# A change to a kernel

A Trainium2 kernel in Tile for eight cores. Each change is traced through the code before it is run; then its result is given, and at the end why.

## The inputs

From the reference program:

~~~python
D_MODEL = 1024
BATCH = 1
SEQ = 512
DEPTH = 1
N_META = 16
EPS = 1e-6
ATT_HEADS = 8
ATT_HEAD_DIM = 64
ATT_WIDTH = ATT_HEADS * ATT_HEAD_DIM
Q_BLOCK = 128
HGRN_HEADS = 8
HGRN_K = 128
HGRN_V = 128
HGRN_KEY_WIDTH = HGRN_HEADS * HGRN_K
HGRN_WIDTH = HGRN_HEADS * HGRN_V
HGRN_CHUNK = 64
N_GROUPS = 4
EXPERTS_PER_GROUP = 8
N_EXPERTS = N_GROUPS * EXPERTS_PER_GROUP
TOP_K = 2
EXPERT_FF = 512
MOE_BLOCK = 128
IN_SIZES = (ATT_WIDTH, ATT_WIDTH, ATT_WIDTH, ATT_HEADS, HGRN_KEY_WIDTH, HGRN_KEY_WIDTH, HGRN_WIDTH, HGRN_WIDTH, D_MODEL, D_MODEL)
IN_WIDTH = sum(IN_SIZES)
kernel_name = 'hybrid_fox_hgrn2_hier_moe_block'
_drawn_inputs = setup_float32
def setup_float32(seed: int = 0) -> dict:
    key = jax.random.key(0)
    ks = jax.random.split(key, 18)
    n = jax.random.normal
    f32 = jnp.float32
    return {
        'x': n(ks[0], (BATCH, SEQ, D_MODEL), f32),
        'meta_tokens': n(ks[1], (N_META, D_MODEL), f32),
        'norm_mix_w': 1.0 + 0.02 * n(ks[2], (DEPTH, D_MODEL), f32),
        'w_in': n(ks[3], (DEPTH, D_MODEL, IN_WIDTH), f32) * D_MODEL ** -0.5,
        'attn_forget_b': 3.0 + 0.5 * n(ks[4], (DEPTH, ATT_HEADS), f32),
        'hgrn_lb_logits': 0.1 * n(ks[5], (DEPTH + 1, HGRN_KEY_WIDTH), f32),
        'hgrn_norm_w': 1.0 + 0.02 * n(ks[6], (DEPTH, HGRN_V), f32),
        'w_attn_out': n(ks[7], (DEPTH, ATT_WIDTH, D_MODEL), f32) * ATT_WIDTH ** -0.5,
        'w_hgrn_out': n(ks[8], (DEPTH, HGRN_WIDTH, D_MODEL), f32) * HGRN_WIDTH ** -0.5,
        'w_o': n(ks[9], (DEPTH, D_MODEL, D_MODEL), f32) * D_MODEL ** -0.5,
        'norm_ffn_w': 1.0 + 0.02 * n(ks[10], (DEPTH, D_MODEL), f32),
        'w_router_group': n(ks[11], (DEPTH, D_MODEL, N_GROUPS), f32) * D_MODEL ** -0.5,
        'b_router_group': 0.01 * n(ks[12], (DEPTH, N_GROUPS), f32),
        'w_router_expert': n(ks[13], (DEPTH, D_MODEL, N_EXPERTS), f32) * D_MODEL ** -0.5,
        'b_router_expert': 0.01 * n(ks[14], (DEPTH, N_EXPERTS), f32),
        'w_expert_in': n(ks[15], (DEPTH, N_EXPERTS, D_MODEL, 2 * EXPERT_FF), f32) * D_MODEL ** -0.5,
        'w_expert_out': n(ks[16], (DEPTH, N_EXPERTS, EXPERT_FF, D_MODEL), f32) * EXPERT_FF ** -0.5,
        'norm_final_w': 1.0 + 0.02 * n(ks[17], (D_MODEL,), f32),
    }
def setup_float32(seed=0):
    import zlib
    import numpy as np
    out = dict(_drawn_inputs(seed))
    spreads = {}
    factors = {'norm_mix_w': 2.969,
     'hgrn_norm_w': 16.431,
     'b_router_group': 26.597,
     'b_router_expert': 27.175,
     'norm_final_w': 8.239,
     'norm_ffn_w': 5.762}
    for name, (base, spread) in spreads.items():
        noise = np.random.default_rng([zlib.crc32(name.encode()), seed]).standard_normal(out[name].shape)
        drawn = base * np.exp(spread * noise) if base else spread * noise
        out[name] = jnp.asarray(drawn.astype(out[name].dtype))
    for name, factor in factors.items():
        out[name] = (out[name] * factor).astype(out[name].dtype)
    return out
def setup_inputs():
    return {k: jnp.asarray(v).astype(jnp.bfloat16) for k, v in setup_float32(0).items()}
~~~

## The kernel

This version passes the check below. Parts that the changes do not touch are left out, as marked.

~~~python
import contextlib
import concourse.bass as bass
import concourse.tile as tile
from concourse import mybir
F32 = mybir.dt.float32
BF = mybir.dt.bfloat16
FH = mybir.dt.float16
ALU = mybir.AluOpType
AF = mybir.ActivationFunctionType
AX = mybir.AxisListType
EPS = 1e-6
GROUPS = [list(range(8))]
R8 = ("core_a", "core_b", "hbm")
def input_shard_spec():
    return {}
def kernel(tc, ins, outs):
    nc = tc.nc
    V, S, P, T, Y = nc.vector, nc.scalar, nc.gpsimd, nc.tensor, nc.sync
    out = outs[0]
    with (
        tc.sbuf_pool(name="sb", bufs=1) as sb,
        tc.sbuf_pool(name="ov", bufs=1) as ov,
# ... lines 23 to 25 left out
    ):
        pools = [es.enter_context(tc.psum_pool(name="ps", bufs=2))]
        def bank(dt=F32, name="b", tag="t"):
            return pools[-1].tile([128, 512 if dt == F32 else 1024], dt, tag=tag, name=name)
        def st(shape, dt=F32, name=None):
            return sb.tile(shape, dt, name=name)
        K = 1024
        def ot(off, shape, dt, name):
            return ov.tile(shape, dt, name=name, offset=off)
        def tt(name):
            return tp.tile([128, 528], F32, tag="T", name=name)
        S.add_instruction(mybir.InstLoadActFuncSet(name=nc.get_next_instruction_name(), act_func_set_id=6, ins=[], outs=[]))
# ... lines 38 to 42 left out
        def xload(qd):
            cs_ = slice(qd * 256, qd * 256 + 256)
            Y.dma_start(out=xt[:, :, cs_], in_=x[0, :, cs_].rearrange("(j p) c -> p j c", p=128))
# ... lines 46 to 48 left out
        S.dma_start(out=rows[0:8, :], in_=ins["norm_mix_w"][0, :].rearrange("(a p) -> a p", a=8))
        S.dma_start(out=xm[:], in_=ins["meta_tokens"][:, :])
        S.dma_start(out=rows[8:16, :], in_=ins["norm_ffn_w"][0, :].rearrange("(a p) -> a p", a=8))
        S.dma_start(out=rows[16:17, :], in_=ins["hgrn_norm_w"][:, :])
        S.dma_start(out=rows[17:19, :], in_=ins["hgrn_lb_logits"][:, bass.ds(pid * 128, 128)])
        w_in = ins["w_in"]
        wi = ot(48 * K, [128, 8, 961], BF, "wi")
        def wload(dst, base, n):
            Y.dma_start(
                out=wi[:, :, dst : dst + n],
                in_=w_in[0, :, bass.ds(pid * n + base, n)].rearrange("(k p) c -> p k c", p=128),
            )
# ... lines 61 to 74 left out
        P.tensor_copy(out=bff[:], in_=bfb[:])
        xown = st([128, 512], BF, "xown")
        for hf in range(2):
            Y.dma_start(out=xown[hf * 64 : hf * 64 + 64, :], in_=x[0, bass.ds(pid * 64, 64), hf * 512 : hf * 512 + 512])
        wat = ot(0, [128, 8, 1024], BF, "wat")
        for hf in range(2):
# ... lines 81 to 83 left out
        wo = ot(32 * K, [128, 8, 1024], BF, "wo")
# ... lines 85 to 94 left out
        for hf in range(2):
# ... lines 96 to 98 left out
        def piece(e, i):
            if i < 2:
                Y.dma_start(out=we1[e][:, i * 4 : i * 4 + 4], in_=ins["w_expert_in"][0, bass.ds(pid + 8 * e, 1), i * 512 : i * 512 + 512].rearrange("e (k p) c -> p (e k) c", p=128))
            else:
                Y.dma_start(out=we2[e][:], in_=ins["w_expert_out"][0, bass.ds(pid + 8 * e, 1)].rearrange("e (k p) c -> p (e k) c", p=128))
        def late(parts, gate):
            for e, i in parts:
                t = we2[e] if i == 2 else we1[e]
                a = i * 4 if i < 2 else 0
                P.tensor_copy(out=t[0:1, a, 0:1], in_=gate)
                piece(e, i)
# ... lines 110 to 118 left out
        mhalf = st([128, 1], F32, "mhalf")
# ... lines 120 to 122 left out
        identf = st([128, 128], F32, "identf")
        P.affine_select(identf[:], zf[:], pattern=[[-1, 128]], compare_op=ALU.not_equal, fill=1.0, base=0, channel_multiplier=1)
        identb = st([128, 128], BF, "identb")
        P.tensor_copy(out=identb[:], in_=identf[:])
        identh = st([128, 128], FH, "identh")
        P.tensor_copy(out=identh[:], in_=identf[:])
# ... lines 129 to 133 left out
        for hf in range(2):
# ... lines 135 to 141 left out
        pair = st([128, 2, 64], F32, "pair")
        for hf in range(2):
# ... lines 144 to 147 left out
        for hf in range(2):
# ... lines 149 to 152 left out
        iot = st([128, 64], BF, "iot")
        P.iota(iot[:], pattern=[[1, 64]], base=0, channel_multiplier=0, allow_small_or_imprecise_dtypes=True)
        man = es.enter_context(tc.manual_schedule(engines={mybir.EngineType.PE, mybir.EngineType.Activation, mybir.EngineType.DVE}))
        def B(i, dt=F32, name="b"):
            return pools[-1].tile([128, 512 if dt == F32 else 1024], dt, tag=f"B{i}", name=name, bufs=1)
# ... lines 158 to 175 left out
        V.tensor_copy(out=cols[:, 0:8], in_=pc[:, 0:8])
# ... lines 177 to 180 left out
        HP = (hh, hl)
        def trans(k):
            pt = B((3, 4, 6, 7, 2)[k % 5], BF, "pt")
            ks = slice(k * 128, k * 128 + 128)
            for j in range(4):
                T.transpose(pt[:, j * 128 : j * 128 + 128], xt[:, j, ks], identb[:])
            S.activation(hh[:, k, 0:512], pt[:, 0:512], AF.Copy, scale=cols[:, k : k + 1])
            V.scalar_tensor_tensor(hl[:, k, 0:512], pt[:, 0:512], cols[:, k : k + 1], hh[:, k, 0:512], ALU.mult, ALU.subtract)
        rst = st([128, 5], F32, "rst")
        pmx = B(5, BF, "pmx")
        def proj(i, c0, name):
            b = B(i, F32, name)
            def part(k0, k1):
                for k in range(k0, k1):
                    for i, h in enumerate(HP):
                        T.matmul(b[:], wi[:, k, c0 : c0 + 128], h[:, k, 0:512], start=(k == 0 and i == 0), stop=(k == 7 and i == 1), skip_group_check=True)
            return b, part
        def kstep(k):
            for i in range(2):
                T.matmul(fh[:], wi[:, k, 128:256], HP[i][:, k, 0:512], start=(k == 0 and i == 0), stop=(k == 7 and i == 1), skip_group_check=True)
# ... lines 201 to 222 left out
        V.tensor_tensor(out=xms[:], in0=pmx[:, 0:128].rearrange("p (k c) -> p k c", k=8), in1=cols[:, 0:8].unsqueeze(2).to_broadcast([128, 8, 16]), op=ALU.mult)
        V.tensor_copy(out=hh[:, :, 512:528], in_=xms[:])
        V.tensor_copy(out=cols[:, 8:19], in_=pmx[:, 264:275])
        V.tensor_tensor(out=hl[:, :, 512:528], in0=xms[:], in1=hh[:, :, 512:528], op=ALU.subtract)
# ... lines 227 to 235 left out
        V.tensor_tensor(out=dl[:], in0=cols[:, 18:19], in1=cols[:, 17:18], op=ALU.subtract)
# ... lines 237 to 241 left out
        wrp = st([128, 8, 36], F32, "wrp")
        P.tensor_tensor(out=wrp[:], in0=wr[:], in1=cols[:, 8:16].unsqueeze(2).to_broadcast([128, 8, 36]), op=ALU.mult)
# ... lines 244 to 263 left out
        def pv(j):
            n = 128 if j < 4 else 16
            b = pvb[j] = B(vbank[j], F32, f"pv{j}")
            for k in range(8):
                for i, h in enumerate(HP):
                    T.matmul(b[0:n, 0:193], h[:, k, j * 128 : j * 128 + n], wi[:, k, 384:577], start=(k == 0 and i == 0), stop=(k == 7 and i == 1))
        def pv_ev(j):
            n = 128 if j < 4 else 16
            b = pvb[j]
            S.activation(vv[0:n, j], b[0:n, 0:64], AF.Copy, scale=rst[0:n, j : j + 1])
            S.activation(vi[0:n, j], b[0:n, 64:192], AF.Copy, scale=rst[0:n, j : j + 1])
            V.tensor_scalar(zfa[0:n, j : j + 1], b[0:n, 192:193], rst[0:n, j : j + 1], bff[0:n], ALU.mult, ALU.add)
        zfh = tt("zfh")
        V.tensor_tensor(out=zfh[:, 0:512], in0=fh[:], in1=rbc[:, 0:512], op=ALU.mult)
        V.tensor_tensor(out=zfh[:, 512:528], in0=pmt[:, 0:16], in1=rbc[:, 512:528], op=ALU.mult)
# ... lines 279 to 296 left out
        V.tensor_tensor(out=db[:, 0:512].rearrange("p (n c) -> p n c", c=64), in0=bv, in1=bv[:, :, 31:32].to_broadcast([128, 8, 64]), op=ALU.subtract)
        V.tensor_tensor(out=db[:, 512:528], in0=bb[:, 512:528], in1=bb[:, 519:520].to_broadcast([128, 16]), op=ALU.subtract)
        V.tensor_scalar(db[:], db[:], 80.0, -80.0, ALU.min, ALU.max)
        V.tensor_tensor(out=qa[0:64, :], in0=qk[0:64, :], in1=rbc[0:64, 0:512], op=ALU.mult)
        ki = tt("ki")
        S.activation(ki[:], db[:], AF.Exp, scale=-1.0)
        e1 = tt("e1")[:, 0:512]
        S.activation(e1[:], db[:, 0:512], AF.Exp)
        V.tensor_copy(out=cs[:, 0, 0:8], in_=bv[:, :, 31])
        V.tensor_copy(out=cs[:, 0, 8:9], in_=bb[:, 519:520])
        V.tensor_copy(out=cs[:, 1, 0:8], in_=bv[:, :, 63])
        V.tensor_copy(out=cs[:, 1, 8:9], in_=bb[:, 527:528])
        V.tensor_tensor(out=cs[:, 1], in0=cs[:, 1], in1=cs[:, 0], op=ALU.subtract)
        V.tensor_tensor(out=ki[:], in0=ki[:], in1=kh[:], op=ALU.mult)
        V.tensor_tensor(out=cs[:, 2, 0:7], in0=cs[:, 1, 0:7], in1=cs[:, 0, 1:8], op=ALU.add)
        V.tensor_tensor(out=cs[:, 2, 8:9], in0=cs[:, 1, 8:9], in1=cs[:, 0, 0:1], op=ALU.add)
        S.activation(cs[:, 2, :], cs[:, 2, :], AF.Exp)
        for j in (2, 3):
            pv_ev(j)
        la = st([128, 5], F32, "la")
        ab = st([128, 5], F32, "ab")
        V.tensor_tensor(out=ka[0:64, 0:512], in0=qk[64:128, :], in1=rbc[64:128, 0:512], op=ALU.mult)
        V.tensor_tensor(out=ka[0:64, 512:528], in0=pmt[64:128, 16:32], in1=rbc[64:128, 512:528], op=ALU.mult)
        V.scalar_tensor_tensor(ab[:], zfa[:], -1.0, zfa[:], ALU.mult, ALU.max)
        S.activation(ab[:], ab[:], AF.Exp, scale=-1.0)
        S.activation(ab[:], ab[:], AF.Ln, bias=1.0)
        V.scalar_tensor_tensor(la[:], zfa[:], 0.0, ab[:], ALU.min, ALU.subtract)
        V.tensor_scalar(la[:], la[:], -8.0, None, ALU.mult)
        V.scalar_tensor_tensor(e1[:], rbc[:, 0:512], 128.0 ** -0.5, e1[:], ALU.mult, ALU.mult)
        qh_part(0, 4)
        kit = ot(85 * K, [128, 5, 128], F32, "kit")
        pk = B(3, F32, "pk")
        for j in range(4):
            T.transpose(pk[:, j * 128 : j * 128 + 128], ki[:, j * 128 : j * 128 + 128], identf[:])
        pkm = B(4, F32, "pkm")
        T.transpose(pkm[0:16, 0:128], ki[:, 512:528], identf[:])
        S.copy(kit[0:16, 4], pkm[0:16, 0:128])
        S.copy(kit[:, 0:4], pk[:].rearrange("p (j c) -> p j c", j=4))
        qh_part(4, 6)
        prow = B(6, F32, "prow")
        prw2 = B(5, F32, "prw2")
        T.matmul(prw2[64:65, 0:16], la[0:16, 4:5], identf[0:16, 0:16], start=True, stop=True)
        for j in range(4):
            T.matmul(prow[64:65, j * 128 : j * 128 + 128], la[:, j : j + 1], identf[:], start=True, stop=True)
        qh_part(6, 8)
        V.tensor_tensor_scan(ka[64:65, 512:528], of[64:65, 0:16], prw2[64:65, 0:16], 0.0, ALU.mult, ALU.add)
        V.tensor_tensor_scan(ka[64:65, 0:512], of[64:65, 0:1].to_broadcast([1, 512]), prow[64:65, :], ka[64:65, 527:528], ALU.mult, ALU.add)
        st_sc = ot(92 * K, [128, 8, 128], F32, "st_sc")
        uu = ot(96 * K, [128, 7, 128], F32, "uu")
        pm = B(4, F32, "pm")
        T.matmul(pm[:, 0:128], kit[0:16, 4], vi[0:16, 4], start=True, stop=True)
        S.activation(st_sc[:, 0], pm[:, 0:128], AF.Copy, scale=cs[:, 2, 8:9])
        pkv = [B(7, F32, "pkv0"), B(2, F32, "pkv1")]
        for j in range(4):
# ... lines 351 to 354 left out
        pg, g_part = proj(1, 577, "pg")
        qi = tt("qi")[:, 0:512]
        V.tensor_tensor(out=qi[:], in0=qh[:], in1=e1[:], op=ALU.mult)
        sc = ot(100 * K, [128, 4, 2, 64], F32, "sc")
        P.memset(sc[:], 0.0)
        def state(n):
            pv_ = pkv[n % 2][:, (n // 2) * 128 : (n // 2) * 128 + 128]
            if n == 0:
                V.tensor_tensor(out=uu[:, 0], in0=st_sc[:, 0], in1=pv_, op=ALU.add)
            else:
                V.scalar_tensor_tensor(uu[:, n], uu[:, n - 1], cs[:, 2, n - 1 : n], pv_, ALU.mult, ALU.add)
            S.activation(st_sc[:, n + 1], uu[:, n], AF.Copy, scale=cs[:, 2, n : n + 1])
        def scmask():
            for hf in range(2):
                sl = slice(hf * 64, hf * 64 + 64)
                V.tensor_tensor(out=sc[sl, :, hf, :], in0=psc[sl, 0:256].rearrange("p (j c) -> p j c", j=4), in1=hmask[sl, :].unsqueeze(1).to_broadcast([64, 4, 64]), op=ALU.mult)
        send = st([128, 8, 3, 64], BF, "send")
        recv = st([128, 8, 3, 64], BF, "recv")
# ... lines 373 to 375 left out
        A = {}
        def a_scores(i):
            w = 128 * (i + 1)
            qs_ = qa[:, i * 128 : i * 128 + 128]
            b = B(sbank[i], F32, f"sco{i}")
            bm = b[:, w : w + 16] if i < 3 else B(5, F32, "scm")[:, 0:16]
            T.matmul(b[:, 0:w], qs_, ka[:, 0:w], start=True, stop=False)
            T.matmul(b[:, w - 128 : w], identb[:], negm[:], start=False, stop=True)
            T.matmul(bm, qs_, ka[:, 512:528], start=True, stop=True)
            A[i] = dict(b=b, bm=bm, w=w)
        def a_max(i):
            a = A[i]
            mx = a["mx"] = st([128, 1], F32, f"mx{i}")
            if i < 3:
                V.tensor_reduce(mx[:], a["b"][:, 0 : a["w"] + 16], AX.X, ALU.max)
                V.tensor_scalar(mx[:], mx[:], -0.125, None, ALU.mult)
            else:
                mm = st([128, 1], F32, "mm")
                V.tensor_reduce(mm[:], a["bm"], AX.X, ALU.max)
                V.tensor_reduce(mx[:], a["b"][:], AX.X, ALU.max)
                V.tensor_scalar(mx[:], mx[:], mm[:], -0.125, ALU.max, ALU.mult)
        def a_exp(i):
            a = A[i]
            b, bm, w, mx = a["b"], a["bm"], a["w"], a["mx"]
            sm = a["sm"] = st([128, 2], F32, f"sm{i}")
            pp = a["pp"] = tp.tile([128, 528], FH, tag="pp", name=f"pp{i}", bufs=4)
            if i < 3:
                S.activation(pp[:, 0 : w + 16], b[:, 0 : w + 16], AF.Exp, scale=0.125, bias=mx[:], accum_out=sm[:, 0:1])
            else:
                S.activation(pp[:, 0:w], b[:, 0:w], AF.Exp, scale=0.125, bias=mx[:], accum_out=sm[:, 0:1])
                S.activation(pp[:, w : w + 16], bm, AF.Exp, scale=0.125, bias=mx[:], accum_out=sm[:, 1:2])
        def a_norm(i):
            a = A[i]
            w, sm, pp = a["w"], a["sm"], a["pp"]
            rs = st([128, 1], F32, f"rs{i}")
            if i < 3:
                V.reciprocal(rs[:], sm[:, 0:1])
            else:
                V.tensor_tensor(out=rs[:], in0=sm[:, 0:1], in1=sm[:, 1:2], op=ALU.add)
                V.reciprocal(rs[:], rs[:])
            V.tensor_scalar(pp[:, 0 : w + 16], pp[:, 0 : w + 16], rs[:], None, ALU.mult)
        def a_trans(i):
            a = A[i]
            w, pp = a["w"], a["pp"]
            ptp = B(pbank[i], FH, f"ptp{i}")
            for j in range(i + 1):
                T.transpose(ptp[:, j * 128 : j * 128 + 128], pp[:, j * 128 : j * 128 + 128], identh[:])
            T.transpose(ptp[0:16, 512:640], pp[:, w : w + 16], identh[:])
            pT = a["pT"] = tp.tile([128, 5, 128], FH, tag="pT", name=f"pT{i}", bufs=2)
            V.tensor_copy(out=pT[:, 0 : i + 1], in_=ptp[:, 0:w].rearrange("p (j c) -> p j c", c=128))
            S.copy(pT[0:16, 4], ptp[0:16, 512:640])
        def a_out(i):
            pT = A[i]["pT"]
            poa = A[i]["po"] = B(obank[i], F32, f"poa{i}")
            for j in range(i + 1):
                T.matmul(poa[0:64, 0:128], vv[:, j], pT[:, j], start=(j == 0), stop=False)
            T.matmul(poa[0:64, 0:128], vv[0:16, 4], pT[0:16, 4], start=False, stop=True)
        def a_send(i):
            pav = A[i]["po"][0:64, 0:128].rearrange("p (s c) -> p s c", c=64)
            S.copy(send[0:64, 2 * i : 2 * i + 2, 2, :], pav)
            V.tensor_tensor(out=send[64:128, 2 * i : 2 * i + 2, 2, :], in0=pav, in1=send[0:64, 2 * i : 2 * i + 2, 2, :], op=ALU.subtract)
        a_scores(0)
        psc = B(5, F32, "psc")
# ... lines 439 to 465 left out
        def hgrn_out(js):
            for j in js:
                T.matmul(po[:, j * 128 : j * 128 + 128], vi[:, j], sc[:, j].rearrange("p a c -> p (a c)"), start=True, stop=False)
                for hf in range(2):
                    n = 2 * j + hf
                    T.matmul(po[:, n * 64 : n * 64 + 64], st_sc[:, n], qi[:, n * 64 : n * 64 + 64], start=False, stop=(hf == 1))
# ... lines 472 to 480 left out
        a_send(0)
        gz = tt("gz")[:, 0:512]
        V.tensor_tensor(out=gz[:], in0=pg[:], in1=rbc[:, 0:512], op=ALU.mult)
        S.activation(gz[:], gz[:], AF.Exp, scale=-1.0)
        hgrn_out((2, 3))
        V.tensor_scalar(gz[:], gz[:], 1e18, 1.0, ALU.min, ALU.add)
        S.activation(gz[:], gz[:], AF.Ln)
        S.activation(gz[:], gz[:], AF.Exp, scale=-1.0)
        ga, ga_part = proj(1, 705, "ga")
        osq = ot(102 * K, [128, 512], BF, "osq")
        S.activation(osq[:], po[:], AF.Square)
        a_trans(3)
        a_out(2)
# ... lines 494 to 496 left out
        T.matmul(pms[:], o128[:], osq[:], start=True, stop=True)
        ors = tt("ors")[:, 0:512]
        S.activation(ors[:], pms[:], AF.Ln, bias=epsc[:])
        S.activation(ors[:], ors[:], AF.Exp, scale=-0.5)
        og = tt("og")[:, 0:512]
        V.scalar_tensor_tensor(og[:], po[:], cols[:, 16:17], gz[:], ALU.mult, ALU.mult)
        a_out(3)
# ... lines 504 to 506 left out
        V.tensor_tensor(out=og[:], in0=og[:], in1=ors[:], op=ALU.mult)
        ohv = og[:].rearrange("p (s c) -> p s c", c=64)
        S.copy(send[:, :, 0, :], ohv)
        V.tensor_tensor(out=send[:, :, 1, :], in0=ohv, in1=send[:, :, 0, :], op=ALU.subtract)
        with tc.collective(replica_groups=GROUPS, shared_outs=[recv[:]], sems=1) as cc:
            (r,) = cc.sems
# ... lines 513 to 525 left out
        for gi, b in ((0, ga), (1, gb)):
            gt = tt(f"gt{gi}")[:, 0:512]
            V.tensor_tensor(out=gt[:], in0=b[:], in1=rbc[:, 0:512], op=ALU.mult)
            S.activation(gt[:], gt[:], AF.Tanh, scale=0.5)
            V.tensor_scalar(gsend[:, :, gi, :], gt[:].rearrange("p (s c) -> p s c", c=64), 0.5, 0.5, ALU.mult, ALU.add)
        with tc.collective(replica_groups=GROUPS, shared_outs=[grecv[:]], sems=1) as cc:
            (r,) = cc.sems
            inc = cc.remote_dma_broadcast_einops(grecv[:], gsend[:], remote_sem=r, rearrange="R p S a f -> S p R a f")
            cc.wait_inc(r, inc, acquire=[grecv[:]])
        es.close()
        pools.append(es2.enter_context(tc.psum_pool(name="ps2", bufs=4, reuse_waits="tile")))
        es2.enter_context(tc.manual_schedule(engines={mybir.EngineType.PE}))
        def X(dt=F32, name="x"):
            return bank(dt, name, "x")
        def Z(dt=F32, name="z"):
            return bank(dt, name, "z")
        late([(2, i) for i in range(3)], grecv[0:1, 0, 0, 0:1])
        mixh = st([128, 8, 64], BF, "mixh")
        mixl = st([128, 8, 64], BF, "mixl")
        for q in range(2):
            ya = X(F32, "ya")
            yh = X(F32, "yh")
            for mi in range(4):
                m_ = q * 4 + mi
                ms = slice(m_ * 128, m_ * 128 + 128)
                for h in range(8):
                    T.matmul(ya[:, mi * 64 : mi * 64 + 64], wat[:, h, ms], recv[:, h, 2, :], start=(h == 0), stop=(h == 7))
            for mi in range(4):
                m_ = q * 4 + mi
                ms = slice(m_ * 128, m_ * 128 + 128)
                for h in range(8):
                    for a in range(2):
                        T.matmul(yh[:, mi * 64 : mi * 64 + 64], whg[:, h, ms], recv[:, h, a, :], start=(h == 0 and a == 0), stop=(h == 7 and a == 1))
            qs = slice(q * 4, q * 4 + 4)
            t1 = tt(f"t1{q}")[:, 0:256].rearrange("p (m c) -> p m c", c=64)
            V.tensor_tensor(out=t1[:], in0=ya[:, 0:256].rearrange("p (m c) -> p m c", c=64), in1=grecv[:, qs, 0, :], op=ALU.mult)
            t2 = tt(f"t2{q}")[:, 0:256].rearrange("p (m c) -> p m c", c=64)
            V.tensor_tensor(out=t2[:], in0=yh[:, 0:256].rearrange("p (m c) -> p m c", c=64), in1=grecv[:, qs, 1, :], op=ALU.mult)
            V.tensor_tensor(out=t1[:], in0=t1[:], in1=t2[:], op=ALU.add)
            S.copy(mixh[:, qs], t1[:])
            V.tensor_tensor(out=mixl[:, qs], in0=t1[:], in1=mixh[:, qs], op=ALU.subtract)
        ph = Z(F32, "ph")
        for k in range(8):
            for i, mx_ in enumerate((mixh, mixl)):
                for hf in range(2):
                    T.matmul(ph[hf * 64 : hf * 64 + 64, :], mx_[:, k], wo[:, k, hf * 512 : hf * 512 + 512], start=(k == 0 and i == 0), stop=(k == 7 and i == 1), skip_group_check=True)
        hm = st([128, 512], F32, "hm")
        V.tensor_tensor(out=hm[:], in0=ph[:], in1=xown[:], op=ALU.add)
        def tok_rstd(src, nm):
            sq = tt(nm + "sq")[:, 0:512]
            s1 = st([128, 1], F32, nm + "s1")
            S.activation(sq[:], src, AF.Square, accum_out=s1[:])
            pq = Z(F32, nm + "pq")
            T.matmul(pq[:, 0:1], pair[:].rearrange("p a b -> p (a b)"), s1[:], start=True, stop=True)
            rr = st([128, 1], F32, nm + "rr")
            V.tensor_scalar(s1[:], pq[:, 0:1], EPS, None, ALU.add)
            P.tensor_tensor(out=rr[:], in0=s1[:], in1=mhalf[:], op=ALU.pow)
            return rr
        r2 = tok_rstd(hm[:], "m")
        vo = st([128, 512], BF, "vo")
        V.scalar_tensor_tensor(vo[:], hm[:], r2[:], wfb[:], ALU.mult, ALU.mult)
        ev = ot(0, [128, 8, 512], BF, "ev")
        eg = st([128, 8, 32], BF, "eg")
        pht = Z(F32, "pht")
        for q in range(4):
            T.transpose(pht[:, q * 128 : q * 128 + 128], hm[:, q * 128 : q * 128 + 128], identf[:])
        hmT = tt("hmT")[:, 0:512].rearrange("p (q h c) -> p q h c", q=4, h=2)
        S.copy(hmT[:], pht[:].rearrange("p (q h c) -> p q h c", q=4, h=2))
        pl = Z(F32, "pl")
        for k in range(8):
            for dup in range(2):
                T.matmul(pl[dup * 64 : dup * 64 + 64, 0:36], hmT[:, k % 4, k // 4, :], wrp[:, k, :], start=(k == 0), stop=(k == 7), skip_group_check=True)
        lg = st([128, 36], F32, "lg")
        V.scalar_tensor_tensor(lg[:], pl[:, 0:36], r2[:], brt[:], ALU.mult, ALU.add)
        gm = st([128, 8], F32, "gm")
        V.tensor_reduce(gm[:, 0:1], lg[:, 0:4], AX.X, ALU.max)
        V.tensor_scalar(gm[:, 1:2], gm[:, 0:1], -1.0, None, ALU.mult)
        ge = st([128, 4], F32, "ge")
        S.activation(ge[:], lg[:, 0:4], AF.Exp, bias=gm[:, 1:2], accum_out=gm[:, 2:3])
        gk = st([128, 4], F32, "gk")
        V.tensor_scalar(gk[:], lg[:, 0:4], gm[:, 0:1], -1e30, ALU.is_lt, ALU.mult)
        es = st([128, 4, 8], F32, "es")
        V.tensor_tensor(out=es[:], in0=lg[:, 4:36].rearrange("p (g e) -> p g e", g=4), in1=gk[:].unsqueeze(2).to_broadcast([128, 4, 8]), op=ALU.add)
        esf = es[:].rearrange("p g e -> p (g e)")
        t8 = st([128, 8], F32, "t8")
        V.max(t8[:], esf)
        nv = st([128, 4], F32, "nv")
        V.tensor_scalar(nv[:, 0:1], t8[:, 0:1], -1.0, None, ALU.mult)
        ex = st([128, 32], F32, "ex")
        S.activation(ex[:], esf, AF.Exp, bias=nv[:, 0:1])
        S.activation(nv[:, 1:2], t8[:, 1:2], AF.Exp, bias=nv[:, 0:1])
        V.tensor_scalar(nv[:, 2:3], nv[:, 1:2], 1.0, gm[:, 2:3], ALU.add, ALU.mult)
        V.reciprocal(nv[:, 3:4], nv[:, 2:3])
        V.scalar_tensor_tensor(ex[:], esf, t8[:, 1:2], ex[:], ALU.is_ge, ALU.mult)
        go_ = st([128, 32], BF, "go_")
        V.tensor_scalar(go_[:], ex[:], nv[:, 3:4], None, ALU.mult)
        with tc.collective(replica_groups=GROUPS, shared_outs=[ev[:], eg[:]], sems=2) as cc:
            r, rg = cc.sems
            inc = cc.remote_dma_broadcast_einops(ev[:], vo[:], remote_sem=r, repeat="R p f -> S p R f")
            incg = cc.remote_dma_broadcast_einops(eg[:], go_[:], remote_sem=rg, repeat="R p f -> S p R f")
            cc.wait_inc(r, inc, acquire=[ev[:]])
            cc.wait_inc(rg, incg, acquire=[eg[:]])
        late([(3, i) for i in range(3)], ev[0:1, 0, 0:1])
        trf = tri[:].rearrange("p a b -> p (a b)")
        gr = st([128, 8], F32, "gr")
        V.tensor_reduce(gr[:], go_[:].rearrange("p (g j) -> p j g", g=4), AX.X, ALU.add)
        mr = st([128, 8], BF, "mr")
        V.tensor_scalar(mr[:], gr[:], 0.0, None, ALU.is_gt)
        grh = st([128, 8], BF, "grh")
        V.tensor_scalar(grh[:], gr[:], 0.5, None, ALU.mult)
        keep = Z(F32, "keep")
        def idle(n):
            for i in range(n):
                T.matmul(keep[:], vo[:, 0:128], vo[:], start=True, stop=True)
        idle(11)
        prp = Z(F32, "prp")
        T.matmul(prp[:, 0:8], trf, mr[:], start=True, stop=True)
        idle(2)
        prb = st([128, 8], BF, "prb")
        V.tensor_scalar(prb[:], prp[:, 0:8], 1000.0, None, ALU.add)
        hr = ot(20 * K, [128, 2, 8, 16], BF, "hr")
        for m_ in range(2):
            V.tensor_tensor(
                out=hr[:, m_],
                in0=iot[:, m_ * 16 : m_ * 16 + 16].unsqueeze(1).to_broadcast([128, 8, 16]),
                in1=prb[:].unsqueeze(2).to_broadcast([128, 8, 16]),
                op=ALU.is_equal,
            )
            V.tensor_tensor(out=hr[:, m_], in0=hr[:, m_], in1=grh[:].unsqueeze(2).to_broadcast([128, 8, 16]), op=ALU.mult)
        eg4 = eg[:].rearrange("p r (g j) -> p r g j", g=4)
        mk = st([128, 8, 4], BF, "mk")
        V.tensor_scalar(mk[:].unsqueeze(3), eg4[:, :, :, bass.ds(pid, 1)], 0.0, None, ALU.is_gt)
        pp_ = Z(F32, "ppos")
        T.matmul(pp_[:, 0:32], trf, mk[:].rearrange("p r e -> p (r e)"), start=True, stop=False)
        for rr in range(7):
            nr = 7 - rr
            T.matmul(pp_[:, (rr + 1) * 4 : 32], onea[:], mk[:, rr : rr + 1, :].to_broadcast([128, nr, 4]), start=False, stop=(rr == 6))
        po3 = st([128, 32], BF, "po3")
        V.tensor_scalar(po3[:], pp_[:, 0:32], 1000.0, None, ALU.add)
        pos = st([128, 32], F32, "pos")
        def dispatch(oneh, xg, po3, hook=None):
            for rr in range(8):
                V.tensor_tensor(
                    out=oneh[:, rr],
                    in0=iot[:].unsqueeze(1).to_broadcast([128, 4, 64]),
                    in1=po3[:, rr * 4 : rr * 4 + 4].unsqueeze(2).to_broadcast([128, 4, 64]),
                    op=ALU.is_equal,
                )
            if hook:
                hook()
            bx = [[X(F32, f"bx{half}{dd}") for dd in range(2)] for half in range(2)]
            for rr, d in [(rr, dd * 2 + d2) for dd in range(2) for rr in range(8) for d2 in range(2)]:
                    for half in range(2):
                        hs = slice(half * 64, half * 64 + 64)
                        T.matmul(bx[half][d // 2][:, (d % 2) * 256 : (d % 2) * 256 + 256], ev[hs, rr, d * 128 : d * 128 + 128], oneh[hs, rr].rearrange("p e c -> p (e c)"), start=(rr == 0 and d % 2 == 0), stop=(rr == 7), skip_group_check=True)
            for dd in range(2):
                for half in range(2):
                    kk = half * 4 + dd * 2
                    (S.copy if half else V.tensor_copy)(xg[:, kk : kk + 2].rearrange("p a c -> p (a c)"), bx[half][dd][:])
        def slots(oneh, oT, gs, go):
            pgs = Z(F32, "pgs")
            pb = [Z(BF, f"pb{pr_}") for pr_ in range(2)]
            for pr_ in range(2):
                for rr in range(8):
                    T.matmul(pgs[:, pr_ * 4 : pr_ * 4 + 4], oneh[0:64, rr, pr_ * 2 : pr_ * 2 + 2].rearrange("p e c -> p (e c)"), go[0:64, rr], start=(rr == 0), stop=(rr == 7))
            for pr_ in range(2):
                for rr in range(8):
                    T.transpose(pb[pr_][:, rr * 64 : rr * 64 + 64], oneh[0:64, rr, pr_ * 2 : pr_ * 2 + 2].rearrange("p e c -> p (e c)"), identb[0:64, 0:64])
            for pr_ in range(2):
                for hf in range(2):
                    sl = slice(hf * 64, hf * 64 + 64)
                    V.tensor_scalar(gs[sl, pr_ : pr_ + 1], pgs[sl, pr_ * 4 + pr_ * 2 + hf : pr_ * 4 + pr_ * 2 + hf + 1], 0.5, None, ALU.mult)
            for pr_ in range(2):
                (V.tensor_copy if pr_ else S.copy)(oT[:, pr_].rearrange("p r c -> p (r c)"), pb[pr_][:, 0:512])
        def ffn_in(xg, acts, hook=None):
            bh = [X(F32, f"bh{e}") for e in range(4)]
            for e in range(4):
                if e == 2 and hook:
                    hook()
                for m_ in range(8):
                    for k in (0, 4, 1, 5, 2, 6, 3, 7):
                        T.matmul(bh[e][:, m_ * 64 : m_ * 64 + 64], we1[e][:, k, m_ * 128 : m_ * 128 + 128], xg[:, k, e * 64 : e * 64 + 64], start=(k == 0), stop=(k == 7))
            for e in range(4):
                sl_ = tt(f"sl{e}")[:, 0:256]
                S.activation(sl_[:], bh[e][:, 0:256], AF.Tanh, scale=0.5)
                V.scalar_tensor_tensor(sl_[:], sl_[:], 1.0, bh[e][:, 0:256], ALU.add, ALU.mult)
                V.tensor_tensor(out=acts[:, e].rearrange("p a c -> p (a c)"), in0=sl_[:], in1=bh[e][:, 256:512], op=ALU.mult)
        def ffn_mid(acts):
            by = [[X(F32, f"by{pr_}{c}") for c in range(2)] for pr_ in range(2)]
            for pr_ in range(2):
                for c in range(2):
                    for h in range(2):
                        for k in range(4):
                            for hf in range(2):
                                T.matmul(by[pr_][c][hf * 64 : hf * 64 + 64, h * 256 : h * 256 + 256], acts[:, pr_ * 2 + hf, k], we2[pr_ * 2 + hf][:, k, h * 512 + c * 256 : h * 512 + c * 256 + 256], start=(k == 0), stop=(k == 3), skip_group_check=True)
            return by
        def ffn_out(acts, gs, ys, oT, sink):
            by = ffn_mid(acts)
            for pr_ in range(2):
                V.tensor_scalar(ys[:, 0, pr_], by[pr_][0][:], gs[:, pr_ : pr_ + 1], None, ALU.mult)
                S.activation(ys[:, 1, pr_], by[pr_][1][:], AF.Copy, scale=gs[:, pr_ : pr_ + 1])
            for c in range(2):
                bc = [Z(F32, f"bc{c}{r2_}") for r2_ in range(4)]
                for rr in range(8):
                    i = rr % 2
                    for pr_ in range(2):
                        for half in range(2):
                            T.matmul(bc[rr // 2][half * 64 : half * 64 + 64, i * 256 : i * 256 + 256], oT[:, pr_, rr], ys[:, c, pr_, half * 256 : half * 256 + 256], start=(pr_ == 0), stop=(pr_ == 1), skip_group_check=True)
                for r2_ in range(4):
                    rs_ = slice(r2_ * 2, r2_ * 2 + 2)
                    dst = sink[c][:, rs_].rearrange("p a c -> p (a c)")
                    V.tensor_tensor(out=dst, in0=bc[r2_][:], in1=dst, op=ALU.add)
        def finish(send_parts, gather, fall, rall, fin, nm):
            sqf = tt(nm + "sqf")[:, 0:512]
            s1f = st([128, 2], F32, nm + "s1f")
            r3 = st([128, 1], F32, nm + "r3")
            pf = X(F32, nm + "pf")
            fo = [ot((8 + c) * K - c * 512, [128, 256], BF, f"{nm}fo{c}") for c in range(2)]
            recs = [a for a, _, _ in send_parts]
            T.matmul(pf[:], identf[:], hm[:], start=True, stop=False, skip_group_check=True)
            with tc.collective(replica_groups=GROUPS, shared_outs=[a[:] for a in recs] + [fall[:], rall[:]], sems=5) as cc:
                q = cc.sems
                incs = []
                for c, (dst, src, pat) in enumerate(send_parts):
                    kw = {"sizes": {"q": 16}} if "q" in pat else {}
                    incs.append(cc.remote_dma_broadcast_einops(dst[:], src[:], remote_sem=q[c], rearrange=pat, **kw))
                for c in range(2):
                    cs_ = slice(c * 256, c * 256 + 256)
                    cc.wait_inc(q[c], incs[c], acquire=[recs[c][:]])
                    gather(c, pf)
                    V.tensor_tensor(out=fo[c][:], in0=pf[:, cs_], in1=wlb[:, cs_], op=ALU.mult)
                    S.activation(sqf[:, cs_], pf[:, cs_], AF.Square, accum_out=s1f[:, c : c + 1])
                    incs.append(cc.remote_dma_broadcast_einops(fall[:, c], fo[c][:], remote_sem=q[2 + c], repeat="R p f -> S p R f"))
                pq = Z(F32, nm + "pqf")
                for c in range(2):
                    T.matmul(pq[:, 0:1], pair[:].rearrange("p a b -> p (a b)"), s1f[:, c : c + 1], start=(c == 0), stop=(c == 1))
                S.activation(r3[:], pq[:, 0:1], AF.Ln, bias=epsc[:])
                S.activation(r3[:], r3[:], AF.Exp, scale=-0.5)
                incr = cc.remote_dma_broadcast_einops(rall[:], r3[:], remote_sem=q[4], repeat="R p f -> S p R f")
                for c in range(2):
                    cc.wait_inc(q[2 + c], incs[2 + c], acquire=[fall[:, c]])
                cc.wait_inc(q[4], incr, acquire=[rall[:]])
            oc = out[0].rearrange("(r t) (h f) -> h t r f", t=64, h=2)
            for a, b in ((0, 2), (2, 5), (5, 8)):
                for rr in range(a, b):
                    V.tensor_scalar(fin[:, rr], fall[:, :, rr], rall[:, rr], None, ALU.mult)
                for hf in range(2):
                    (S if hf else Y).dma_start(out=oc[hf, :, a:b], in_=fin[hf * 64 : hf * 64 + 64, a:b].rearrange("t r c f -> t r (c f)"))
        oneh = ot(10 * K, [128, 8, 4, 64], BF, "oneh")
        xg = ot(14 * K, [128, 8, 256], BF, "xg")
        gs = st([128, 2], F32, "gs")
        ms = st([128, 8], BF, "ms")
        psp = Z(F32, "psp")
        psb = st([128, 8], BF, "psb")
        def srows():
            with nc.allow_low_precision("counts of at most 4"):
                V.tensor_reduce(ms[:], mk[:], AX.X, ALU.add)
            T.matmul(psp[:, 0:8], trf, ms[:], start=True, stop=True)
            V.tensor_scalar(psb[:], psp[:, 0:8], 1000.0, None, ALU.add)
        dispatch(oneh, xg, po3, srows)
        hs = ot(22 * K, [128, 8, 32], BF, "hs")
        V.tensor_tensor(out=hs[:], in0=iot[:, 0:32].unsqueeze(1).to_broadcast([128, 8, 32]), in1=psb[:].unsqueeze(2).to_broadcast([128, 8, 32]), op=ALU.is_equal)
        pPm = Z(F32, "pPm")
        for pr_ in range(2):
            for rr in range(8):
                T.matmul(
                    pPm[:, pr_ * 256 : pr_ * 256 + 256].rearrange("p (m r q) -> p m r q", m=2, r=8)[:, :, rr],
                    oneh[0:64, rr, pr_ * 2 : pr_ * 2 + 2].rearrange("p e c -> p (e c)"),
                    hs[0:64, rr].rearrange("p (m q) -> p m q", m=2),
                    start=True,
                    stop=True,
                    skip_group_check=True,
                )
        pR = Z(BF, "pR")
        for m_ in range(2):
            T.transpose(pR[:, m_ * 64 : m_ * 64 + 64], hr[0:64, m_].rearrange("p j q -> p (j q)"), identb[0:64, 0:64])
        Rg = st([128, 2, 64], BF, "Rg")
        S.copy(Rg[:].rearrange("p a c -> p (a c)"), pR[:, 0:128])
        Pm = st([128, 2, 2, 128], BF, "Pm")
        S.copy(Pm[:].rearrange("p a m c -> p (a m c)"), pPm[:])
        cnt = st([1, 98], F32, "cnt")
        cnti = st([1, 2], mybir.dt.int32, "cnti")
        def counts():
            mka = tt("mka")[:, 0:128].bitcast(BF)
            P.tensor_scalar(mka[:], eg[:].rearrange("p r e -> p (r e)"), 0.0, None, ALU.is_gt)
            pcn = Z(F32, "pcn")
            T.matmul(pcn[0:1, 0:256], onea[:, 0:1], mka[:], start=True, stop=True)
            V.tensor_reduce(cnt[:, 0:32], pcn[0:1, 0:256].rearrange("p (r e) -> p e r", e=32), AX.X, ALU.add)
            V.tensor_reduce(cnt[:, 32:96].rearrange("p (r j) -> p r j", j=8), pcn[0:1, 0:256].rearrange("p (r g j) -> p r j g", g=4, j=8), AX.X, ALU.add)
            V.tensor_reduce(cnt[:, 96:97], cnt[:, 0:32], AX.X, ALU.max)
            V.tensor_reduce(cnt[:, 97:98], cnt[:, 32:96], AX.X, ALU.max)
            V.tensor_copy(out=cnti[:, 0:1], in_=cnt[:, 96:97])
            V.tensor_scalar(cnti[:, 1:2], cnt[:, 97:98], 2.0, cnt[:, 96:97], ALU.mult, ALU.max)
        acts = ot(18 * K, [128, 4, 4, 64], BF, "acts")
        ffn_in(xg, acts, counts)
        tc.no_sync_barrier()
        S.add_instruction(mybir.InstLoadActFuncSet(name=nc.get_next_instruction_name(), act_func_set_id=6, ins=[], outs=[]))
        ys = ot(20 * K, [128, 2, 2, 512], BF, "ys")
        by = ffn_mid(acts)
        for pr_ in range(2):
            V.tensor_copy(out=ys[:, 0, pr_], in_=by[pr_][0][:])
            S.copy(ys[:, 1, pr_], by[pr_][1][:])
        snd = [ot((24 + 2 * c) * K, [128, 2, 512], BF, f"snd{c}") for c in range(2)]
        rec = [ot((28 + 2 * c) * K, [128, 2, 512], BF, f"rec{c}") for c in range(2)]
        for c in range(2):
            for m_ in range(2):
                bp = Z(F32, f"bp{c}{m_}")
                for pr_ in range(2):
                    T.matmul(bp[:], Pm[:, pr_, m_], ys[:, c, pr_], start=(pr_ == 0), stop=(pr_ == 1))
                (S.copy if m_ else V.tensor_copy)(snd[c][:, m_], bp[:])
        fall = ot(40 * K, [128, 2, 8, 256], BF, "fall")
        rall = st([128, 8, 1], F32, "rall")
        fin = ot(10 * K, [128, 8, 2, 256], BF, "fin")
        def gather(c, pf):
            for m_ in range(2):
                for h in range(2):
                    T.matmul(pf[h * 64 : h * 64 + 64, c * 256 : c * 256 + 256], Rg[:, m_], rec[c][:, m_, h * 256 : h * 256 + 256], start=False, stop=(m_ == 1), skip_group_check=True)
        finish([(rec[c], snd[c], "R (S q) m f -> S (R q) m f") for c in range(2)], gather, fall, rall, fin, "")
        nmax = nc.values_load(cnti[:, 0:1], min_val=0, max_val=512)
        over = nc.values_load(cnti[:, 1:2], min_val=0, max_val=1024)
        with tc.If(over > 64):
# ... lines 847 to 854 left out
            go = st([128, 8, 4], BF, "go")
            V.tensor_copy(out=go[:].unsqueeze(3), in_=eg4[:, :, :, bass.ds(pid, 1)])
            V.tensor_copy(out=pos[:], in_=po3[:])
            pox = st([128, 32], BF, "pox")
            with tc.For_i(0, nmax, 64):
# ... lines 860 to 863 left out
                ffn_out(actx, gs, ysx, oTx, partx)
                V.tensor_scalar(pos[:], pos[:], -64.0, None, ALU.add)
            precx = [ot((32 + 4 * c) * K, [128, 8, 256], BF, f"precx{c}") for c in range(2)]
            fallx = ot(40 * K, [128, 2, 8, 256], BF, "fallx")
            finx = ot(10 * K, [128, 8, 2, 256], BF, "finx")
            def gatherx(c, pf):
                for rr in range(8):
                    T.matmul(pf[:, c * 256 : c * 256 + 256], identb[:], precx[c][:, rr], start=False, stop=(rr == 7), skip_group_check=True)
            finish([(precx[c], partx[c], "R p S f -> S p R f") for c in range(2)], gatherx, fallx, rall, finx, "x")
~~~

## The check

Each version is built for the chip and then run in the instruction-level simulator with its race detector on. The run must end, and the outputs must be finite and agree with the reference within bounds. A version can fail by a data race, a semaphore race, a deadlock, NaN or inf, wrong values, a read of memory that it has not written, or a refusal by the build. The simulator fills memory that was never written with NaN and refuses most reads of bytes that still belong to an earlier tile. Tile gives a tile its slot at its first write; tiles of one tag take their slots in the order in which the code first writes them, while other ready work may be reordered; a deadlock over slots is found when the kernel is built.

## Change 1, to the kernel above

~~~diff
--- before.py
+++ after.py
@@ -563,57 +563,57 @@
             V.tensor_tensor(out=t2[:], in0=yh[:, 0:256].rearrange("p (m c) -> p m c", c=64), in1=grecv[:, qs, 1, :], op=ALU.mult)
             V.tensor_tensor(out=t1[:], in0=t1[:], in1=t2[:], op=ALU.add)
             S.copy(mixh[:, qs], t1[:])
-            V.tensor_tensor(out=mixl[:, qs], in0=t1[:], in1=mixh[:, qs], op=ALU.subtract)
+            if q == 0:
+                P.tensor_tensor(out=mixl[:, qs], in0=t1[:], in1=mixh[:, qs], op=ALU.subtract)
+            else:
+                V.tensor_tensor(out=mixl[:, qs], in0=t1[:], in1=mixh[:, qs], op=ALU.subtract)
         ph = Z(F32, "ph")
-        for k in range(8):
+        for q in range(2):
             for i, mx_ in enumerate((mixh, mixl)):
-                for hf in range(2):
-                    T.matmul(ph[hf * 64 : hf * 64 + 64, :], mx_[:, k], wo[:, k, hf * 512 : hf * 512 + 512], start=(k == 0 and i == 0), stop=(k == 7 and i == 1), skip_group_check=True)
+                for k in range(q * 4, q * 4 + 4):
+                    for hf in range(2):
+                        T.matmul(ph[hf * 64 : hf * 64 + 64, :], mx_[:, k], wo[:, k, hf * 512 : hf * 512 + 512], start=(k == 0 and i == 0), stop=(k == 7 and i == 1), skip_group_check=True)
         hm = st([128, 512], F32, "hm")
         V.tensor_tensor(out=hm[:], in0=ph[:], in1=xown[:], op=ALU.add)
-        def tok_rstd(src, nm):
-            sq = tt(nm + "sq")[:, 0:512]
-            s1 = st([128, 1], F32, nm + "s1")
-            S.activation(sq[:], src, AF.Square, accum_out=s1[:])
-            pq = Z(F32, nm + "pq")
-            T.matmul(pq[:, 0:1], pair[:].rearrange("p a b -> p (a b)"), s1[:], start=True, stop=True)
-            rr = st([128, 1], F32, nm + "rr")
-            V.tensor_scalar(s1[:], pq[:, 0:1], EPS, None, ALU.add)
-            P.tensor_tensor(out=rr[:], in0=s1[:], in1=mhalf[:], op=ALU.pow)
-            return rr
-        r2 = tok_rstd(hm[:], "m")
+        sqm = tt("sqm")[:, 0:512]
+        ssm = st([128, 1], F32, "ssm")
+        r2 = st([128, 1], F32, "r2")
+        S.activation(sqm[:], hm[:], AF.Square, accum_out=ssm[:])
+        pht = Z(F32, "pht")
+        for q in range(4):
+            T.transpose(pht[:, q * 128 : q * 128 + 128], hm[:, q * 128 : q * 128 + 128], identf[:])
+        pqm = Z(F32, "pqm")
+        T.matmul(pqm[:, 0:1], pair[:].rearrange("p a b -> p (a b)"), ssm[:], start=True, stop=True)
+        hmT = tt("hmT")[:, 0:512].rearrange("p (q h c) -> p q h c", q=4, h=2)
+        S.copy(hmT[:], pht[:].rearrange("p (q h c) -> p q h c", q=4, h=2))
+        V.tensor_scalar(ssm[:], pqm[:, 0:1], EPS, None, ALU.add)
+        P.tensor_tensor(out=r2[:], in0=ssm[:], in1=mhalf[:], op=ALU.pow)
         vo = st([128, 512], BF, "vo")
         V.scalar_tensor_tensor(vo[:], hm[:], r2[:], wfb[:], ALU.mult, ALU.mult)
         ev = ot(0, [128, 8, 512], BF, "ev")
         eg = st([128, 8, 32], BF, "eg")
-        pht = Z(F32, "pht")
-        for q in range(4):
-            T.transpose(pht[:, q * 128 : q * 128 + 128], hm[:, q * 128 : q * 128 + 128], identf[:])
-        hmT = tt("hmT")[:, 0:512].rearrange("p (q h c) -> p q h c", q=4, h=2)
-        S.copy(hmT[:], pht[:].rearrange("p (q h c) -> p q h c", q=4, h=2))
         pl = Z(F32, "pl")
         for k in range(8):
-            for dup in range(2):
-                T.matmul(pl[dup * 64 : dup * 64 + 64, 0:36], hmT[:, k % 4, k // 4, :], wrp[:, k, :], start=(k == 0), stop=(k == 7), skip_group_check=True)
+            T.matmul(pl[:, 0:36], hmT[:, k % 4, k // 4, :].unsqueeze(1).to_broadcast([128, 2, 64]), wrp[:, k, :], start=(k == 0), stop=(k == 7))
         lg = st([128, 36], F32, "lg")
         V.scalar_tensor_tensor(lg[:], pl[:, 0:36], r2[:], brt[:], ALU.mult, ALU.add)
         gm = st([128, 8], F32, "gm")
         V.tensor_reduce(gm[:, 0:1], lg[:, 0:4], AX.X, ALU.max)
-        V.tensor_scalar(gm[:, 1:2], gm[:, 0:1], -1.0, None, ALU.mult)
-        ge = st([128, 4], F32, "ge")
-        S.activation(ge[:], lg[:, 0:4], AF.Exp, bias=gm[:, 1:2], accum_out=gm[:, 2:3])
         gk = st([128, 4], F32, "gk")
         V.tensor_scalar(gk[:], lg[:, 0:4], gm[:, 0:1], -1e30, ALU.is_lt, ALU.mult)
         es = st([128, 4, 8], F32, "es")
         V.tensor_tensor(out=es[:], in0=lg[:, 4:36].rearrange("p (g e) -> p g e", g=4), in1=gk[:].unsqueeze(2).to_broadcast([128, 4, 8]), op=ALU.add)
         esf = es[:].rearrange("p g e -> p (g e)")
         t8 = st([128, 8], F32, "t8")
+        V.tensor_scalar(gm[:, 1:2], gm[:, 0:1], -1.0, None, ALU.mult)
         V.max(t8[:], esf)
+        ge = st([128, 4], F32, "ge")
+        S.activation(ge[:], lg[:, 0:4], AF.Exp, bias=gm[:, 1:2], accum_out=gm[:, 2:3])
         nv = st([128, 4], F32, "nv")
+        S.activation(nv[:, 1:2], t8[:, 0:1], AF.Exp, scale=-1.0, bias=t8[:, 1:2])
         V.tensor_scalar(nv[:, 0:1], t8[:, 0:1], -1.0, None, ALU.mult)
         ex = st([128, 32], F32, "ex")
         S.activation(ex[:], esf, AF.Exp, bias=nv[:, 0:1])
-        S.activation(nv[:, 1:2], t8[:, 1:2], AF.Exp, bias=nv[:, 0:1])
         V.tensor_scalar(nv[:, 2:3], nv[:, 1:2], 1.0, gm[:, 2:3], ALU.add, ALU.mult)
         V.reciprocal(nv[:, 3:4], nv[:, 2:3])
         V.scalar_tensor_tensor(ex[:], esf, t8[:, 1:2], ex[:], ALU.is_ge, ALU.mult)
@@ -634,24 +634,8 @@
         grh = st([128, 8], BF, "grh")
         V.tensor_scalar(grh[:], gr[:], 0.5, None, ALU.mult)
         keep = Z(F32, "keep")
-        def idle(n):
-            for i in range(n):
-                T.matmul(keep[:], vo[:, 0:128], vo[:], start=True, stop=True)
-        idle(11)
-        prp = Z(F32, "prp")
-        T.matmul(prp[:, 0:8], trf, mr[:], start=True, stop=True)
-        idle(2)
-        prb = st([128, 8], BF, "prb")
-        V.tensor_scalar(prb[:], prp[:, 0:8], 1000.0, None, ALU.add)
-        hr = ot(20 * K, [128, 2, 8, 16], BF, "hr")
-        for m_ in range(2):
-            V.tensor_tensor(
-                out=hr[:, m_],
-                in0=iot[:, m_ * 16 : m_ * 16 + 16].unsqueeze(1).to_broadcast([128, 8, 16]),
-                in1=prb[:].unsqueeze(2).to_broadcast([128, 8, 16]),
-                op=ALU.is_equal,
-            )
-            V.tensor_tensor(out=hr[:, m_], in0=hr[:, m_], in1=grh[:].unsqueeze(2).to_broadcast([128, 8, 16]), op=ALU.mult)
+        for i in range(8):
+            T.matmul(keep[:], vo[:, 0:128], vo[:], start=True, stop=True)
         eg4 = eg[:].rearrange("p r (g j) -> p r g j", g=4)
         mk = st([128, 8, 4], BF, "mk")
         V.tensor_scalar(mk[:].unsqueeze(3), eg4[:, :, :, bass.ds(pid, 1)], 0.0, None, ALU.is_gt)
@@ -785,6 +769,8 @@
         dispatch(oneh, xg, po3, srows)
         hs = ot(22 * K, [128, 8, 32], BF, "hs")
         V.tensor_tensor(out=hs[:], in0=iot[:, 0:32].unsqueeze(1).to_broadcast([128, 8, 32]), in1=psb[:].unsqueeze(2).to_broadcast([128, 8, 32]), op=ALU.is_equal)
+        prp = Z(F32, "prp")
+        T.matmul(prp[:, 0:8], trf, mr[:], start=True, stop=True)
         pPm = Z(F32, "pPm")
         for pr_ in range(2):
             for rr in range(8):
@@ -796,16 +782,27 @@
                     stop=True,
                     skip_group_check=True,
                 )
-        pR = Z(BF, "pR")
-        for m_ in range(2):
-            T.transpose(pR[:, m_ * 64 : m_ * 64 + 64], hr[0:64, m_].rearrange("p j q -> p (j q)"), identb[0:64, 0:64])
-        Rg = st([128, 2, 64], BF, "Rg")
-        S.copy(Rg[:].rearrange("p a c -> p (a c)"), pR[:, 0:128])
         Pm = st([128, 2, 2, 128], BF, "Pm")
         S.copy(Pm[:].rearrange("p a m c -> p (a m c)"), pPm[:])
+        prb = st([128, 8], BF, "prb")
+        V.tensor_scalar(prb[:], prp[:, 0:8], 1000.0, None, ALU.add)
+        hr = ot(20 * K, [128, 2, 8, 16], BF, "hr")
+        for m_ in range(2):
+            V.tensor_tensor(
+                out=hr[:, m_],
+                in0=iot[:, m_ * 16 : m_ * 16 + 16].unsqueeze(1).to_broadcast([128, 8, 16]),
+                in1=prb[:].unsqueeze(2).to_broadcast([128, 8, 16]),
+                op=ALU.is_equal,
+            )
+            V.tensor_tensor(out=hr[:, m_], in0=hr[:, m_], in1=grh[:].unsqueeze(2).to_broadcast([128, 8, 16]), op=ALU.mult)
+        Rg = st([128, 2, 64], BF, "Rg")
         cnt = st([1, 98], F32, "cnt")
         cnti = st([1, 2], mybir.dt.int32, "cnti")
         def counts():
+            pR = Z(BF, "pR")
+            for m_ in range(2):
+                T.transpose(pR[:, m_ * 64 : m_ * 64 + 64], hr[0:64, m_].rearrange("p j q -> p (j q)"), identb[0:64, 0:64])
+            S.copy(Rg[:].rearrange("p a c -> p (a c)"), pR[:, 0:128])
             mka = tt("mka")[:, 0:128].bitcast(BF)
             P.tensor_scalar(mka[:], eg[:].rearrange("p r e -> p (r e)"), 0.0, None, ALU.is_gt)
             pcn = Z(F32, "pcn")
~~~

### Trace

1. The diff, in order:
 - `mixl` for q == 0 moves from VectorE to GpSimd.
 - The `ph` loop becomes q, i, k, hf.
 - `tok_rstd` is inlined as `sqm`, `ssm`, `r2`, `pqm`; `pht`/`hmT` move ahead of `vo`.
 - `pl` becomes one matmul per k with a broadcast stationary operand.
 - `gm[:, 1:2]`, `ge` and `nv[:, 1:2]` move; `nv[:, 1:2]` gets new operands.
 - `idle` becomes eight inline matmuls into `keep`.
 - `prp`, `prb`, `hr` move behind `dispatch`; `pR` and the `Rg` copy move into `counts`.

2. GpSimd `mixl`: `P.tensor_tensor(out=mixl[:, qs], in0=t1[:], in1=mixh[:, qs]...)`. All three operands are SBUF, so the rule of the Trainium skill's PSUM page that GpSimd cannot reach PSUM is respected. `mixh[:, 0:4]` comes from `S.copy` just above, `t1` from VectorE; these are tracked cross-engine dependencies. Does the q == 1 VectorE write meet the GpSimd one? The halves are 0:4 and 4:8, disjoint. The reader `mx_[:, k]` on TensorE takes k 0 to 3 from GpSimd and 4 to 7 from VectorE, and both writes precede the loop. `t1` of q == 0 holds its T slot until GpSimd has read it; that read depends on nothing later, so it adds no cycle.

3. `ph` order. First trip: q=0, i=0, k=0, hf=0 and 1, each with start true, on partitions 0–63 and 64–127. Does the second start clear the first half's bits? The clear covers one bank times the written quadrants, so hf=1 clears quadrants 2 and 3 only. Then k=1..3 with `mixh`, k=0..3 with `mixl`; start needs i == 0, so `mixl` k=0 accumulates. Last: q=1, i=1, k=7 has stop. Each half gets 16 products, the same set as before, with only rounding order changed. The loop name q is not read afterwards before being rebound.

4. `r2`: `ssm` is written by the Square's `accum_out`, read by the `pqm` matmul, then overwritten by `V.tensor_scalar(ssm[:], pqm[:, 0:1], ...)`. The overwrite depends on `pqm`, which has read `ssm`, so it follows that read. `r2` is written by the GpSimd `pow` from SBUF operands and feeds `vo` and `lg` afterwards. `pht` reads `hm` and `identf`, both written. The T tag keeps its sequence: the square buffer first, then `hmT`. Each of `pht`, `pqm` has its own z bank, so no start flag crosses groups.

5. `pl`: `hmT[:, k % 4, k // 4, :].unsqueeze(1).to_broadcast([128, 2, 64])` is a stationary operand of dims 128 partitions, 2 with step 0, 64 with step 1. That is 128 columns, the array's width; moving is 36 columns; output is 128 × 36. Columns 0–63 and 64–127 hold the same token values, so output partition p and p+64 agree, as the two `dup` matmuls gave. Is the pattern legal? The Trainium skill's SBUF page describes an operand as dim 0 for partitions with later dims as element steps along the partition, which this fits; a step of 0 is already used on a moving operand, `mk[:, rr : rr + 1, :].to_broadcast([128, nr, 4])`. The FWL limits do not apply to fp32. A builder check demanding a flat stationary operand is not excluded by a printed line, so this is the access to rank as residual risk. The bank is private: start at k=0, stop at k=7, and dropping `skip_group_check` leaves one plain group.

6. Router arithmetic. `S.activation(nv[:, 1:2], t8[:, 0:1], AF.Exp, scale=-1.0, bias=t8[:, 1:2])` gives exp(t8_1 − t8_0), equal to the old exp(t8_1 + nv_0). Could `t8_1` be a masked −1e30 value? The winning group alone has eight unmasked experts, so the top two are ordinary. `t8` is written by `V.max` before. `gm[:, 1:2]` is written before `ge` reads it as bias, and `gm[:, 2:3]` before `nv[:, 2:3]` uses it. `ex` still reads `nv[:, 0:1]`, written on the preceding line.

7. Z tiles (4 banks), in order of first write on TensorE: ph, pht, pqm, pl, keep, ppos, psp, prp, pPm, pR, pcn, bp00. Does any tile wait on something behind it in TensorE's order?
 - keep at worst waits for ph, freed by `hm`; ppos at worst for pht, freed by the `hmT` copy.
 - psp (in the hook, before the bx matmuls) at worst waits for pqm, freed by `ssm`.
 - prp at worst waits for pl, freed by `lg`; pPm at worst for keep, whose last access is its eighth matmul.
 - pR at worst waits for ppos, freed by `po3`; pcn at worst for psp, freed by `psb`.
 - bp00 at worst waits for prp, freed by `prb`.
 Every releaser depends on earlier TensorE work only. The chain closes.

8. The moved `hr`: `ot(20 * K, [128, 2, 8, 16], BF)` is 512 bytes, 20K to 20.5K. Neighbours: xg 14K–18K; acts 4·4·64·2 = 2048 bytes, 18K–20K; hs 22K–22.5K; ys 20K–24K. Does hr land on live bytes? acts ends exactly at 20K, so no overlap. ys overlaps hr, and is first written after `ffn_mid`, while hr's reader, the pR transposes, runs in `counts` at e == 2 of `ffn_in`, earlier on TensorE; ys must await hr's release, which depends on nothing of ys. Weights once in this region were consumed by the yh matmuls well before.

9. `hr` inputs: `mr`, `grh` are sb tiles written before; `prb` is written from `prp`. For m_=0 and 1 the compare and multiply are complete before transposes of `hr[0:64, m_]`, a [64, 128] block to 128 × 64. In `pR` columns 0–63 and 64–127, bf16 output with identity 64 × 64, unit step and even runs, so elements land at their addresses.

10. `counts` is called when e == 2, so `hr` and `Rg` exist by then. Could TensorE stall for ever at pR? `hr` needs VectorE work fed by prp and `mr`, both before `ffn_in`; VectorE's act work depending on bh2 and bh3 is behind it in the code. `Rg` is written by ScalarE there and first read in `gather`, after the collective's receive. The overflow branch uses `identb` instead, so nothing reads Rg unwritten.

11. `idle` removal: `keep` takes eight matmuls, each with start and stop, and is never read. Printed uses of `idle` and `tok_rstd` are all replaced; lines 847–854 and 860–863 are left out.

12. Weighing: orders, slots, overlays and values all close. The riskiest new access is the zero-step stationary operand of `pl`; its 128 columns and partition-only dim 0 fit the operand form of step 5, and the two copies give identical rows. The small remainder is a refusal of that operand by the build. The forecast is a pass.

Verdict before the run: it passes the check (chance of passing: 83 in 100).

### Result

The version was refused by the build.

~~~text
AssertionError: matmul: the stationary operand (lhsT) lowers to [[528, 128], [0, 2], [1, 64]], which must be a [K, M] pattern with exactly one free dimension (got 3 dims including the partition dim); slice or rearrange lhsT so its free dims merge (the compiler back end: "RHS AP can only have one free dimension")
~~~

## Trying a fix

Step 5 ranked this operand of `pl` as the risk. Row step 528 is the T tile's width; [0, 2] and [1, 64] are the broadcast and token dims, and a zero step cannot merge. The stationary operand needs one free dimension: the old `dup` loop supplies 64 plain columns.

~~~diff
--- before.py
+++ after.py
@@ -595,5 +595,6 @@
         pl = Z(F32, "pl")
         for k in range(8):
-            T.matmul(pl[:, 0:36], hmT[:, k % 4, k // 4, :].unsqueeze(1).to_broadcast([128, 2, 64]), wrp[:, k, :], start=(k == 0), stop=(k == 7))
+            for dup in range(2):
+                T.matmul(pl[dup * 64 : dup * 64 + 64, 0:36], hmT[:, k % 4, k // 4, :], wrp[:, k, :], start=(k == 0), stop=(k == 7), skip_group_check=True)
         lg = st([128, 36], F32, "lg")
         V.scalar_tensor_tensor(lg[:], pl[:, 0:36], r2[:], brt[:], ALU.mult, ALU.add)
~~~

Each `pl` matmul now loads 64 columns of step 1, as in the version that passed. The two halves lie in different quadrants, so the start of one leaves the other's bits. No buffer or bank is added. The refusal came during the build, so the moved `hr`, the z bank order and the new `ph` order have not yet run; by the counts of steps 7 to 9 they close. A pass is likely. Chance of passing: 86 in 100.

The patched version passed the check.

The build accepts the patched version and the whole check passes, so the other parts of change 1 hold together; none was tested alone, and nothing was run on a chip. The patch cures the fault for the check, and gives up one part of the change, the single `pl` matmul per k. Another place to mend is the copy that fills `hmT`, by storing the token columns twice in a wider tile. In the forecast, "by the counts of steps 7 to 9" misplaces the `ph` order, which step 3 traces.

## Why change 1 failed

Two free dims with counts above 1, as [0, 2] and [1, 64] here, merge only if the outer step equals the inner step times the inner count. The rule that the stationary operand has exactly one free dim comes from the build's message. Before the change `hmT[:, k % 4, k // 4, :]` was one contiguous run, and `dup` repeated the matmul, not the operand's columns.

On a chip. The build refuses this version, so no program exists and nothing reaches a chip.

The trace in hindsight. Step 5 stood on the exact line and derived the right dims, then accepted them on two borrowed supports. The general form of an engine operand is no evidence that a matmul's stationary operand may keep two free dims. The other, `mk[:, rr : rr + 1, :].to_broadcast([128, nr, 4])`, is a moving operand. The printed stationary operands gave the warning: the multi-dim ones are flattened to one run, as in `pair[:].rearrange("p a b -> p (a b)")` and `oneh[0:64, rr, pr_ * 2 : pr_ * 2 + 2].rearrange("p e c -> p (e c)")`, while the moving `hs[0:64, rr].rearrange("p (m q) -> p m q", m=2)` is written with two, though those two would merge. Step 12 rests on the same false fit. Steps 5 and 12 did name a refusal by the build as the remaining risk, yet a chance of 83 treated it as remote.

Step 7 is not at fault: the patched version keeps its order of z tiles and passed.

To carry over. When a change gives a matmul's stationary operand a broadcast or multi-dim view, check that its free dims merge into one (outer step equal to inner step times inner count, and a zero step cannot merge); a pattern accepted for a moving operand is no evidence.
